# A change to a kernel

A Trainium2 kernel in raw Bass. Each change is traced through the code before it is run; then its result is given, and at the end why.

## The inputs

From the reference program:

~~~python
D_MODEL = 2048
BATCH = 1
SEQ = 256
DEPTH = 2
N_A_LAYERS = DEPTH // 2
N_B_LAYERS = DEPTH - N_A_LAYERS
RWKV_HEAD = 64
RWKV_HEADS = D_MODEL // RWKV_HEAD
D_DECAY_LORA = max(32, int(round(1.8 * D_MODEL ** 0.5 / 32)) * 32)
D_AAA_LORA = max(32, int(round(1.8 * D_MODEL ** 0.5 / 32)) * 32)
D_GATE_LORA = max(32, int(round(0.6 * D_MODEL ** 0.8 / 32)) * 32)
GN_EPS = 64e-5
MOBA_HEAD_DIM = 128
MOBA_HEADS = D_MODEL // MOBA_HEAD_DIM
MOBA_BLOCK = 256
MOBA_TOPK = 3
MOBA_Q_CHUNK = 32
NEG = -1e30
D_FF = ((8 * D_MODEL // 3 + 255) // 256) * 256
ALPHA = (2 * DEPTH) ** 0.25
BETA = (8 * DEPTH) ** -0.25
LN_EPS = 1e-5
kernel_name = "yoco_rwkv7_moba_deepnorm"
_drawn_inputs = setup_inputs
def setup_inputs(seed: int = 0) -> dict:
    key = jax.random.key(seed)
    ks = iter(jax.random.split(key, 40))
    f32 = jnp.float32
    D, F, H, N = D_MODEL, D_FF, RWKV_HEADS, RWKV_HEAD
    A, Bn = N_A_LAYERS, N_B_LAYERS
    HD = MOBA_HEADS * MOBA_HEAD_DIM
    def dense(shape, fan_in, scale=1.0):
        return jax.random.normal(next(ks), shape, f32) * (scale * fan_in ** -0.5)
    def noise(shape, s):
        return jax.random.normal(next(ks), shape, f32) * s
    ratio = jnp.arange(D, dtype=f32) / (D - 1)
    w0_base = -6.0 + 5.0 * ratio ** 0.85 + 0.5
    return {
        "x": jax.random.normal(next(ks), (BATCH, SEQ, D), f32),
        "a_mix": jax.random.uniform(next(ks), (A, 6, D), f32, 0.1, 0.9),
        "a_w_r": dense((A, D, D), D),
        "a_w_k": dense((A, D, D), D),
        "a_w_v": dense((A, D, D), D),
        "a_w_o": dense((A, D, D), D, BETA),
        "a_w0": w0_base[None, :] + noise((A, D), 0.1),
        "a_w1": dense((A, D, D_DECAY_LORA), D, 0.1),
        "a_w2": dense((A, D_DECAY_LORA, D), D_DECAY_LORA, 0.1),
        "a_a0": noise((A, D), 0.1),
        "a_a1": dense((A, D, D_AAA_LORA), D, 0.1),
        "a_a2": dense((A, D_AAA_LORA, D), D_AAA_LORA, 0.1),
        "a_g1": dense((A, D, D_GATE_LORA), D),
        "a_g2": dense((A, D_GATE_LORA, D), D_GATE_LORA),
        "a_k_k": 0.85 + noise((A, D), 0.02),
        "a_k_a": 1.0 + noise((A, D), 0.02),
        "a_r_k": -0.04 + noise((A, H, N), 0.02),
        "a_lnx_w": 1.0 + noise((A, D), 0.02),
        "a_lnx_b": noise((A, D), 0.02),
        "kv_w_k": dense((D, HD), D),
        "kv_w_v": dense((D, HD), D),
        "b_w_q": dense((Bn, D, HD), D),
        "b_w_o": dense((Bn, HD, D), HD, BETA),
        "ffn_w_gate": dense((DEPTH, D, F), D),
        "ffn_w_up": dense((DEPTH, D, F), D),
        "ffn_w_down": dense((DEPTH, F, D), F, BETA),
        "ln1_w": 1.0 + noise((DEPTH, D), 0.02),
        "ln1_b": noise((DEPTH, D), 0.02),
        "ln2_w": 1.0 + noise((DEPTH, D), 0.02),
        "ln2_b": noise((DEPTH, D), 0.02),
    }
def setup_inputs(seed=0):
    import zlib
    import numpy as np
    out = dict(_drawn_inputs(seed))
    spreads = {}
    factors = {'a_w1': 8.0,
     'a_w2': 8.0,
     'a_a0': 5.771,
     'a_a1': 8.0,
     'a_a2': 8.0,
     'a_k_k': 8.0,
     'a_k_a': 8.0,
     'a_r_k': 7.811,
     'a_lnx_w': 8.0,
     'a_lnx_b': 8.0}
    for name, (base, spread) in spreads.items():
        noise = np.random.default_rng([zlib.crc32(name.encode()), seed]).standard_normal(out[name].shape)
        drawn = base * np.exp(spread * noise) if base else spread * noise
        out[name] = __import__('jax').numpy.asarray(drawn.astype(out[name].dtype))
    for name, factor in factors.items():
        out[name] = (out[name] * factor).astype(out[name].dtype)
    return out
~~~

## The kernel

This version passes the check below. Parts that the changes do not touch are left out, as marked.

~~~python
from contextlib import ExitStack
import numpy as np
import concourse.bass as bass
from concourse import mybir
F32 = mybir.dt.float32
F32R = mybir.dt.float32r
ALU = mybir.AluOpType
ACT = mybir.ActivationFunctionType
AX = mybir.AxisListType
P = 128
D = 2048
T = 256
TT = T // P
KT = D // P
NB = 512
NJ = D // NB
FF = 5632
FT = FF // P
FB = FF // NB
# ... lines 20 to 25 stand in the diff
CJ = KT // KC
CF = FT // KC
LR = 96
LG = 256
HD = 64
CHUNK = 64
PAIRS = D // P
GROUPS = PAIRS // 2
# ... lines 34 to 94 left out
PH = {}
_c = _j = 0
for _name, _jobs, _per in (("proj", 10, CJ), ("wo", NJ, CJ), ("up0", 2 * FB, CJ), ("down0", NJ, CF), ("kvq", 12, CJ),
                           ("ao", NJ, CJ), ("up1", 2 * FB, CJ), ("down1", NJ, CF)):
    assert _c % RING == 0 and _j % 2 == 0
    PH[_name] = (_c, _j)
# ... lines 101 to 104 left out
class Count:
    def __init__(self, sem):
        self.sem, self.base, self.n = sem, 0, 0
    def up(self, ins):
        ins.then_inc(self.sem, 1)
# ... lines 110 to 112 left out
    def enter(self, i, per):
        self.start, self.per = self.n, per
        self.base = i * per + self.start
        self.n = 0
    def leave(self, trips):
        assert self.n == self.per, (self.n, self.per)
        self.base, self.n = 0, self.start + trips * self.per
def trunk(nc, x, rows, rwkv_rows, lora, w, consts, ln_rows, y):
    with ExitStack() as ctx:
        def sem(name):
            return ctx.enter_context(nc.semaphore(name))
# ... lines 124 to 136 left out
        raw = sb("raw", [P, RING, KC, NB])
# ... lines 138 to 145 left out
        ident = sb("ident", [P, P])
# ... lines 147 to 153 left out
        common = sb("common", [P, 36 * 256])
        hThi = sb("hThi", [P, FT, T], F32R)
        hTlo = sb("hTlo", [P, FT, T], F32R)
        ps = ctx.enter_context(nc.psum_tensor("ps", [P, 8, NB], F32))
        def carve(base, at, *shape):
            n = int(np.prod(shape))
            v = base[:, at:at + n]
            if len(shape) == 1:
                return v
            names = "abcd"[:len(shape)]
            return v.rearrange(f"p ({' '.join(names)}) -> p {' '.join(names)}", **{q: n for q, n in zip(names[:-1], shape[:-1])})
        KB = 256
# ... lines 166 to 197 left out
        def mask(at, *shape):
            return carve(masks, at - C_TI, *shape)
# ... lines 200 to 212 left out
        g2p = [tmp("rec2", 2, 2 * P) for _ in range(3)]
        E = carve(big, 36 * KB, 2, TT, 2 * P)
        BH = (A_, K_)
        rk = carve(big, 32 * KB, NB)
        ntmp = carve(big, 36 * KB, TT, NB)
        zf = carve(big, 104 * KB + KB // 2, WHOLE * KC, T)
        rawf = raw[:].rearrange("p s k n -> p s (k n)").rearrange("p s (k n) -> p s k n", k=FK)
        H = carve(common, 0, TT, D)
# ... lines 221 to 226 stand in the diff
        spare = alo.rearrange("p (s k m) t -> p s k (m t)", s=RING, k=KC)
        done = carve(held, 0, TT, D)
        done_k = [done[:, t, 0:KC * NB].rearrange("p (k n) -> p k n", k=KC) for t in range(TT)]
        held_hi = [spare[:, 0], spare[:, 2], done_k[0], carve(held, 32 * KB, KC, NB)]
        held_lo = [spare[:, 1], spare[:, 3], done_k[1], done[:, :, KC * NB:KC * NB + NB]]
        Kn = carve(big, 40 * KB, TT, D)
        Vn = carve(big, 56 * KB, TT, D)
        Qn = carve(big, 72 * KB, TT, D)
# ... lines 235 to 239 left out
        raw_landed = [sem(f"raw_landed{s}") for s in range(RING)]
        hi_done, split_done, chunk_used = sem("hi_done"), sem("split_done"), sem("chunk_used")
        bank_free = [sem("bank_free0"), sem("bank_free1")]
        x_in = [sem(f"x_in{b}") for b in range(NX)]
        warm_set = sem("warm_set")
        rows_in, lnrows_in, wa2_in, id_in = (sem(n) for n in ("rows_in", "lnrows_in", "wa2_in", "id_in"))
        lora1_in = [sem(f"lora1_in{q}") for q in range(NP)]
        lora1_step = sem("lora1_step")
        xt_made, xt_copied, xx_done, rows_made = (
            sem(n) for n in ("xt_made", "xt_copied", "xx_done", "rows_made"))
        lmix_done, lora1_made, lora1_copied, ones_set, lora2_made, lora2_copied = (
            sem(n) for n in ("lmix_done", "lora1_made", "lora1_copied", "ones_set", "lora2_made", "lora2_copied"))
        mix_done, mixhi_done, act_ready = sem("mix_done"), sem("mixhi_done"), sem("act_ready")
        dve_step = sem("dve_step")
        masks_in, h0_in, wb_in, cap_in = (sem(n) for n in ("masks_in", "h0_in", "wb_in", "cap_in"))
        cum_made, cum_read, decay_done, nat_done = (sem(n) for n in ("cum_made", "cum_read", "decay_done", "nat_done"))
        pc_made, pc_set = sem("pc_made"), sem("pc_set")
        ix_set, iz_made, iz_set, ixt_made, ixt_set, first_set, moved = (
            sem(n) for n in ("ix_set", "iz_made", "iz_set", "ixt_made", "ixt_set", "first_set", "moved"))
        y_centred, y_squared = sem("y_centred"), sem("y_squared")
        names = ("tr_made arT_set bkT_set g_made g_set av_made av_set uhw_made uhw_set "
                 "post_made s_made s_set y_made y_set")
        lq = [{n: sem(f"lane{s}_{n}") for n in names.split()} for s in range(2)]
        zz_done, idle_set, y_normed, pool_step = (sem(n) for n in ("zz_done", "idle_set", "y_normed", "pool_step"))
        parb_in, parw_in = ([sem(f"{n}{s}") for s in range(2)] for n in ("parb_in", "parw_in"))
        g2_in = [sem(f"g2_in{s}") for s in range(3)]
        bonus_set, last_z = sem("bonus_set"), sem("last_z")
        npar_in, rk_in, sq_asked, sq_done = (sem(n) for n in ("npar_in", "rk_in", "sq_asked", "sq_done"))
        fill_landed = [sem(f"fill_landed{s}") for s in range(RING)]
        fill_used, fill_copied = sem("fill_used"), sem("fill_copied")
        ix_turned, xt_kept = sem("ix_turned"), sem("xt_kept")
        nk_done = sem("nk_done")
        gate_made, gate_kept = sem("gate_made"), sem("gate_kept")
        z_tr, z_tr_done = sem("z_tr"), sem("z_tr_done")
        zt_kept, zhi_done, w_used = sem("zt_kept"), sem("zhi_done"), sem("w_used")
# ... lines 275 to 281 stand in the diff
        block = ctx.enter_context(nc.Block())
        @block.sync
        def _(sp):
            def chunk(c, s, src):
                if not isinstance(c, int) or c >= RING:
                    sp.wait_ge(split_done, c - (RING - 1))
                sp.dma_start(raw[:, s], src.rearrange("(k p) n -> p k n", p=P)).then_inc(raw_landed[s], 16)
            def stream(c0, mats, kt, col):
                for n, m in enumerate(mats):
                    for j in range(kt // KC):
                        c = n * (kt // KC) + j
                        chunk(c0 + c, c % RING, m[j * KC * P:(j + 1) * KC * P, col])
            def stream_first(c0, m, done):
                for ch in range(CJ):
                    rows = m[ch * KC * P:(ch + 1) * KC * P, 0:NB]
                    if c0 + ch in LANDED:
                        s = ch % RING
                        sp.wait_ge(raw_landed[s], (c0 // RING + 1) * 16)
                        sp.wait_ge(chunk_used, done)
                        sp.dma_start(land[:, ch - RING], rows.rearrange("(k p) n -> p k n", p=P)).then_inc(raw_landed[s], 16)
                    else:
                        chunk(c0 + ch, ch % RING, rows)
            def stream_next(c0, m, cs):
                for ch in range(CJ):
                    rows = m[ch * KC * P:(ch + 1) * KC * P, cs]
                    if ch < PLAIN:
                        sp.wait_ge(chunk_used, c0 - CJ + ch + 1)
                        sp.wait_ge(raw_landed[ch], ((c0 + ch) // RING) * 16)
                        sp.dma_start(raw[:, ch], rows.rearrange("(k p) n -> p k n", p=P)).then_inc(raw_landed[ch], 16)
                    else:
                        chunk(c0 + ch, ch % RING, rows)
            def blocks(c0, mats, kt, n, n0=0):
                per = len(mats) * kt // KC
                if per % RING:
                    with sp.Fori(0, n // 2) as i:
# ... lines 317 to 324 stand in the diff
            xv = x[0].rearrange("(t p) d -> p t d", p=P)
            for b in range(NX):
                cs = slice(XPIECES[b] * P, XPIECES[b + 1] * P)
                if b > 1:
                    sp.wait_ge(x_in[b - 2], 16)
                sp.dma_start(xn[:, :, cs], xv[:, :, cs]).then_inc(x_in[b], 16)
            sp.wait_ge(lora1_in[NP - 1], 48)
            stream(0, [w["k"]], KT, slice(0, NB))
# ... lines 333 to 336 left out
            def load_g2(g):
                if g >= 3:
                    sp.wait_ge(gate_made, g - 2)
                sp.dma_start(g2p[g % 3], lora["g2"][:, g * 2 * P:(g + 1) * 2 * P].rearrange("(k p) n -> p k n", p=P)).then_inc(g2_in[g % 3], 16)
            for n in range(LATE * KT // FK):
                if n == RING:
                    sp.wait_ge(chunk_used, PH["wo"][0])
# ... lines 344 to 347 left out
                if n < RING:
                    sp.wait_ge(split_done, PH["wo"][0] - RING + n + 1)
                else:
                    sp.wait_ge(fill_used, n - RING + 1)
                sp.dma_start(rawf[:, s], w["v"][ch * FK * P:(ch + 1) * FK * P, cs].rearrange("(k p) n -> p k n", p=P)).then_inc(fill_landed[s], 16)
            for g in range(3, GROUPS):
                load_g2(g)
            for g in range(WHOLE):
                sp.wait_ge(fill_used, LATE * KT // FK - RING + g + 1)
                sp.dma_start(raw[:, g], w["o"][g * KC * P:(g + 1) * KC * P, 0:NB].rearrange("(k p) n -> p k n", p=P)).then_inc(fill_landed[g], 16)
            for e, (b, ch) in enumerate(ZOUT):
                if e < RING:
                    sp.wait_ge(w_used, e + 1)
                chunk(PH["wo"][0] + e, e % RING, w["o"][ch * KC * P:(ch + 1) * KC * P, b * NB:(b + 1) * NB])
# ... lines 362 to 364 left out
            blocks(PH["up0"][0] + 2 * CJ, [w["gate"][0], w["up"][0]], KT, FB - 1, 1)
            blocks(PH["down0"][0], [w["down"][0]], FT, NJ)
# ... lines 367 to 371 left out
            for e, (b, ch) in enumerate(OUT):
                chunk(PH["ao"][0] + e, e % RING, w["ao"][ch * KC * P:(ch + 1) * KC * P, b * NB:(b + 1) * NB])
# ... lines 374 to 376 left out
            blocks(PH["up1"][0] + 2 * CJ, [w["gate"][1], w["up"][1]], KT, FB - 1, 1)
            blocks(PH["down1"][0], [w["down"][1]], FT, NJ)
            yv = y[0].rearrange("(t p) d -> p t d", p=P)
            for t in range(TT):
                for b in range(NJ):
                    cs = slice(b * NB, (b + 1) * NB)
                    sp.wait_ge(h_done, 3 * TT + t * NJ + b + 1)
                    sp.dma_start(yv[:, t, cs], Zn[:, t, cs]).then_inc(y_out, 16)
            sp.wait_ge(y_out, 16 * TT * NJ)
        @block.gpsimd
        def _(pool):
# ... lines 388 to 482 left out
            lnw = lambda n: ln_rows[n // 2, n % 2].partition_broadcast(P)
            def load_wb(n, ready, value):
                pool.wait_ge(ready, value)
                nc.gpsimd.dma_start(wb, lnw(n)).then_inc(wb_in, 16)
            def root(n, t):
                pool.wait_ge(var_set, n * TT + t + 1)
                nc.gpsimd.tensor_tensor(rstd[:, t:t + 1], var[:, t:t + 1], small[:, 0:1], ALU.pow).then_inc(root_set, 1)
# ... lines 490 to 497 stand in the diff
            nc.gpsimd.dma_start(cap, consts[:, C_CAP:C_END]).then_inc(cap_in, 16)
# ... lines 499 to 504 stand in the diff
                root(3, t)
        def half(n):
            return slice(n * CHUNK, (n + 1) * CHUNK)
        @block.tensor
        def _(pe):
            mm, tr = nc.tensor.matmul, nc.tensor.transpose
            def chunk(c, ch, parity, kt, hi, lo):
                s = (ch + (CF * parity if kt == FT else 0)) % RING
                pe.wait_ge(split_done, c + (ch + 1))
                for k2 in range(KC):
                    k = ch * KC + k2
                    for t in range(TT):
                        o, tok = ps[:, 2 * parity + t, :], slice(t * P, (t + 1) * P)
                        mm(o, hi[:, k, tok], whi[:, s, k2, :], start=(k == 0), stop=False)
                        mm(o, hi[:, k, tok], wlo[:, s, k2, :], start=False, stop=False)
                        last = mm(o, lo[:, k, tok], whi[:, s, k2, :], start=False, stop=(k == kt - 1))
                last.then_inc(chunk_used, 1)
            def job(c, u, parity, kt, hi, lo):
                pe.wait_ge(bank_free[parity], u + 1)
                for ch in range(kt // KC):
                    chunk(c, ch, parity, kt, hi, lo)
            def last_job(c, u, kt, hi, lo):
                per = kt // KC
                kept = 2 * RING if c + per == CHUNKS else RING
                pe.wait_ge(bank_free[1], u + 1)
                for ch in range(per - kept):
                    chunk(c, ch, 1, kt, hi, lo)
                for t in range(TT):
                    tok = slice(t * P, (t + 1) * P)
                    for ch in range(per - kept, per):
                        s = (ch + (CF if kt == FT else 0)) % RING
                        wh, wl = (held_hi[ch - per + kept], held_lo[ch - per + kept]) if ch < per - RING else (whi[:, s], wlo[:, s])
                        if t == 0:
                            pe.wait_ge(split_done, c + ch + 1)
# ... lines 539 to 550 left out
            def first_job(c, u, ready, ready0):
                pe.wait_ge(bank_free[0], u + 1)
                for ch in range(CJ):
                    pe.wait_ge(ready, ready0 + ch + 1)
                    chunk(c, ch, 0, KT, ahi, alo)
            def jobs(c0, j0, n, kt, hi, lo):
                per = kt // KC
                with pe.Fori(0, n // 2) as i:
                    for b in range(2):
                        job(i * (2 * per) + (c0 + b * per), i + j0 // 2, b, kt, hi, lo)
            def x_turned(g):
# ... lines 562 to 564 left out
                for k2 in range(KC):
                    for t in range(TT):
                        k = g * KC + k2
                        last = tr(ps[:, g % 3, k2 * T + t * P:k2 * T + (t + 1) * P], xn[:, t, k * P:(k + 1) * P], ident[:])
# ... lines 569 to 592 left out
            tr(ps[:, 3, 0:6 * KT], rowsn[0:6 * KT], ident[0:6 * KT, 0:6 * KT]).then_inc(rows_made, 1)
# ... lines 594 to 596 left out
            for k in range(KT):
# ... lines 598 to 600 left out
                if k == 1:
                    pe.wait_ge(lnrows_in, 16)
                    pe.wait_ge(bank_free[0], 1)
                    tr(ps[:, 3, 0:P], rowsl, ident[:]).then_inc(rows_made, 1)
            pe.wait_ge(xt_copied, KT // KC)
            for b in range(2):
                pe.wait_ge(bank_free[b], 1)
# ... lines 608 to 620 left out
            def at(g, a, h):
                return (4 * g + 2 * a + h) * HD
            def columns(g, a, h):
                return slice(at(g, a, h), at(g, a, h) + HD)
# ... lines 625 to 629 left out
            def transposes_of(g):
# ... lines 631 to 633 left out
                for a in range(2):
                    for t in range(TT):
                        j = 2 * a + t
                        last = tr(ps[:, 2, j * P:(j + 1) * P], E[:, 0, t, a * P:(a + 1) * P], ident[:])
                last.then_inc(pc_made, 1)
                for a, q in enumerate(lq):
# ... lines 640 to 644 left out
                    for t in range(TT):
                        tr(arT[:, 0, t], KN_[:, t, pairs], ident[:])
                        tr(arT[:, 1, t], R_[:, t, pairs], ident[:])
                    for n in range(2):
                        for t in range(TT):
                            last = tr(bkT[:, n, t], BH[n][:, t, pairs], ident[:])
# ... lines 651 to 742 left out
            def state(g, c, aside=None):
# ... lines 744 to 749 left out
                for a in (1, 0):
# ... lines 751 to 760 left out
                    at = P if c == 1 else P + CHUNK
# ... lines 762 to 794 left out
            def z_turned(g, bank):
# ... lines 796 to 799 left out
                for k2 in range(KC):
                    for t in range(TT):
                        k = g * KC + k2
                        last = tr(ps[:, bank, k2 * T + t * P:k2 * T + (t + 1) * P], R_[:, t, k * P:(k + 1) * P], ident[:])
                last.then_inc(z_tr, 1)
            part = [0]
            def out_parts(n):
                for _ in range(n):
# ... lines 808 to 811 left out
                    last = mm(ps[:, t, :], zf[:, KC * g + k2, t * P:(t + 1) * P], raw[:, g, k2, :], start=(g == 0 and k2 == 0), stop=False)
# ... lines 813 to 885 left out
            for b in range(2):
                pe.wait_ge(bank_free[b], 6)
# ... lines 888 to 920 left out
            def z_chunk(e):
                b, ch = ZOUT[e]
                if ch == 0:
                    pe.wait_ge(bank_free[b], j // 2 + 1)
                pe.wait_ge(z_tr_done, ZMADE[ch])
                pe.wait_ge(split_done, c + e + 1)
# ... lines 927 to 939 left out
            def normed_job(n, name):
                c, j = PH[name]
                def turned(t, b):
# ... lines 943 to 945 left out
                    for k2 in range(4):
                        k = 4 * b + k2
                        last = tr(ps[:, 4 + b, k2 * P:(k2 + 1) * P], Zn[:, t, k * P:(k + 1) * P], ident[:])
                    last.then_inc(ln_tr, 1)
                def plain(t, ch):
                    tok = slice(t * P, (t + 1) * P)
                    pe.wait_ge(ln_aff, (n * TT + t) * CJ + ch + 1)
                    pe.wait_ge(raw_landed[ch], (c // RING + 1) * 16)
                    for k2 in range(KC):
                        k = ch * KC + k2
                        last = mm(ps[:, t, :], hF[:, k, tok], raw[:, ch, k2, :], start=(k == 0), stop=False)
# ... lines 957 to 960 left out
                pe.wait_ge(bank_free[0], j // 2 + 1)
# ... lines 962 to 964 left out
                    turned(1, b)
                for ch in range(PLAIN):
                    plain(1, ch)
                for ch in range(PLAIN, CJ):
                    pe.wait_ge(ln_hi, n * CJ + ch - PLAIN + 1)
                    chunk(c, ch, 0, KT, ahi, alo)
                pe.wait_ge(ln_hi, (n + 1) * CJ)
                job(c + CJ, j // 2, 1, KT, ahi, alo)
# ... lines 973 to 990 stand in the diff
                for ch in range(CF):
# ... lines 992 to 999 stand in the diff
            normed_job(1, "kvq")
            jobs(PH["kvq"][0] + 2 * CJ, PH["kvq"][1] + 2, 6, KT, ahi, alo)
            c, j = PH["kvq"][0] + 2 * NJ * CJ, PH["kvq"][1] + 2 * NJ
            job(c, j // 2, 0, KT, ahi, alo)
            def heads_tr(i):
                pe.wait_ge(bank_free[i // 2 % 2], (j + i // 2) // 2 + 2)
                if i >= 2:
                    pe.wait_ge(pt_set, i - 1)
                for h in range(2):
                    hs = slice((2 * i + h) * P, (2 * i + h + 1) * P)
                    for n in range(4):
                        last = tr(ps[:, 4 + h, n * P:(n + 1) * P], (Qn, Kn)[n // 2][:, n % 2, hs], ident[:])
# ... lines 1012 to 1021 left out
            def probs_tr(i):
# ... lines 1023 to 1025 left out
                for h in range(2):
                    for n in range(3):
                        last = tr(ps[:, 4 + h, n * P:(n + 1) * P], Sm[i % 2][:, h, n * P:(n + 1) * P], ident[:])
# ... lines 1029 to 1041 left out
            def out_chunk(e):
                b, ch = OUT[e]
                if ch == 0:
                    pe.wait_ge(bank_free[b], PH["ao"][1] // 2 + 1)
                pe.wait_ge(olo_set, ch + 1)
                pe.wait_ge(split_done, PH["ao"][0] + e + 1)
# ... lines 1048 to 1055 left out
            def linear(p, n):
                b, ch = p // 2 + 1, p % 2 * 4 + n
                if ch == 0:
                    pe.wait_ge(bank_free[b % 2], (j + b) // 2 + 1)
                chunk(c + b * CJ, ch, b % 2, KT, ahi, alo)
# ... lines 1061 to 1091 left out
        def _(act):
            A = nc.scalar.activation
            def split_hi(c, u, n):
                for ch in range(n):
                    s = (c + ch if isinstance(c, int) else ch) % RING
                    act.wait_ge(raw_landed[s], ((c + ch) // RING + 1 if isinstance(c, int) else u + ch // RING + 1) * 16)
                    src = raw[:, s]
                    if isinstance(c, int) and c + ch in LANDED:
                        src = land[:, LANDED[c + ch]]
                        act.wait_ge(chunk_used, c + ch - LANDED[c + ch] - RING)
                    elif not isinstance(c, int) or c + ch >= RING:
                        act.wait_ge(chunk_used, c + (ch - RING + 1))
                    nc.scalar.copy(whi[:, s], src).then_inc(hi_done, 1)
            nc.scalar.dma_start(ident[:], consts[:, C_ID:C_ID + P]).then_inc(id_in, 16)
            nc.scalar.dma_start(rowsn[0:6 * KT], rows).then_inc(rows_in, 16)
            nc.scalar.dma_start(rowsl, ln_rows.rearrange("a b n (k p) -> (a b n k) p", p=P)).then_inc(lnrows_in, 16)
            for g in range(KT // KC):
                act.wait_ge(xt_made, g + 1)
                nc.scalar.copy(xT[:, g * KC:(g + 1) * KC, 1:T + 1], ps[:, g % 3, :].rearrange("p (k t) -> p k t", k=KC)).then_inc(xt_copied, 1)
                if g == 0:
                    act.wait_ge(rows_made, 1)
                    nc.scalar.copy(mixT[:], ps[:, 3, 0:6 * KT]).then_inc(bank_free[0], 1)
                elif g == 3:
                    act.wait_ge(rows_made, 2)
                    nc.scalar.copy(lnT[:], ps[:, 3, 0:P]).then_inc(bank_free[1], 1)
            split_hi(0, 0, RING - 1)
            A(nsmall[:, 1:2], ident[:, 0:1], ACT.Tanh)
# ... lines 1119 to 1122 left out
            A(hw[0:LR], ps[0:LR, 4, 0:T], ACT.Tanh).then_inc(lora1_copied, 1)
            act.wait_ge(lora1_made, 2)
            nc.scalar.copy(ha[0:LR], ps[0:LR, 5, 0:T]).then_inc(lora1_copied, 1)
            A(nsmall[:, 0:1], ident[:, 0:1], ACT.Sigmoid)
            act.wait_ge(lora1_made, 3)
            for m in range(2):
                A(hg[:, m], ps[:, 6 + m, 0:T], ACT.Sigmoid).then_inc(lora1_copied, 1)
            for n in range(2 * NJ):
                act.wait_ge(lora2_made, n + 1)
                dst = (L_, A_)[n // NJ][:, :, (n % NJ) * NB:(n % NJ + 1) * NB]
                A(dst, ps[:, LORA_BANKS[n % 3]:LORA_BANKS[n % 3] + 2, :], ACT.Sigmoid).then_inc(lora2_copied, 1)
                operand_hi(0, n)
            split_hi(RING - 1, 0, 1)
            def project(c0, n, dst, col=0):
                with act.Fori(0, n // 2) as i:
                    for b in range(2):
                        split_hi(i * (2 * CJ) + (c0 + b * CJ + RING), i * (2 * CJ // RING) + (c0 + b * CJ + RING) // RING, CJ)
                        act.wait_ge(chunk_used, i * (2 * CJ) + (c0 + (b + 1) * CJ))
                        nc.scalar.copy(dst[:, :, bass.ds(i * (2 * NB) + (col + b * NB), NB)], ps[:, 2 * b:2 * b + 2, :]).then_inc(bank_free[b], 1)
            def decays(g):
# ... lines 1143 to 1147 left out
                A(E[:, 0], ci, ACT.Exp)
                A(E[:, 1], ci, ACT.Exp, scale=-1.0).then_inc(cum_read, 1)
            def own_decays(g):
                cs = slice(g * 2 * P, (g + 1) * 2 * P)
                A(L_[:, :, cs], L_[:, :, cs], ACT.Exp, scale=DECAY).then_inc(decay_done, 1)
            def evacuate(c0, b, dst):
                act.wait_ge(chunk_used, c0 + (b + 1) * CJ)
                nc.scalar.copy(dst[:, :, b * NB:(b + 1) * NB], ps[:, 2 * (b % 2):2 * (b % 2) + 2, :]).then_inc(bank_free[b % 2], 1)
            def square(n):
                act.wait_ge(sq_asked, n + 1)
                A(ntmp, KN_[:, :, n * NB:(n + 1) * NB], ACT.Square).then_inc(sq_done, 1)
            def project_first(n, dst, squares):
                for b in range(NJ - 1 if n < 2 else SOLID):
                    c = (n * NJ + b) * CJ + RING
                    split_hi(c, c // RING, RING)
                    if b in squares:
                        square(squares[b])
                    if n < 2 or b < SOLID - 1:
                        split_hi(c + RING, c // RING + 1, RING)
# ... lines 1167 to 1170 left out
                if n < 2:
                    c = (n * NJ + NJ - 1) * CJ + RING
                    for g in range(CJ):
                        split_hi(c + g, (c + g) // RING, 1)
# ... lines 1175 to 1181 left out
            act.wait_ge(bank_free[0], 6)
            act.wait_ge(bank_free[1], 6)
# ... lines 1184 to 1223 left out
            def squares(g):
                act.wait_ge(y_centred, g + 1)
                A(y_sq, R_[:, :, g * 2 * P:(g + 1) * 2 * P], ACT.Square).then_inc(y_squared, 1)
# ... lines 1227 to 1312 left out
            split_hi(c, 0, 1)
            split_hi(c + 1, 0, 1)
            squares(GROUPS - 1)
            z_hi(6, z_bank(6))
            split_hi(c + 2, 0, 1)
            for g in range(WHOLE):
                z_hi(g, zf[:, KC * g:KC * (g + 1)])
            split_hi(c + 3, 0, 10)
            z_hi(7, z_bank(5))
            split_hi(c + 13, 0, len(ZOUT) + (NJ - 2) * CJ - 13)
            def quiet_jobs(c0, n, kt):
                per = kt // KC
                with act.Fori(0, n // 2 - 1) as i:
                    split_hi(i * (2 * per) + (c0 + RING), i * (2 * per // RING) + (c0 + RING) // RING, 2 * per)
                c = c0 + (n - 2) * per + RING
                split_hi(c, c // RING, 2 * per - RING)
            def norm_affine(n, c0):
                def affine(t):
                    for b in range(NJ):
                        act.wait_ge(ln_tr, (n * TT + t) * NJ + b + 1)
                        for k2 in range(4):
                            k = 4 * b + k2
                            ins = A(hF[:, k, t * P:(t + 1) * P], ps[:, 4 + b, k2 * P:(k2 + 1) * P], ACT.Identity,
# ... lines 1336 to 1343 left out
            def held_out():
                act.wait_ge(bank_free[0], (PH["down1"][1] + NJ - 2) // 2 + 2)
                for ch in range(CHUNKS - 2 * RING, CHUNKS):
                    s, late = ch % RING, ch >= CHUNKS - RING
                    act.wait_ge(raw_landed[s], (ch // RING + 1) * 16)
                    if late:
                        act.wait_ge(chunk_used, ch - 2 * RING + 1)
                    nc.scalar.copy(whi[:, s] if late else held_hi[ch - CHUNKS + 2 * RING], raw[:, s]).then_inc(hi_done, 1)
            def ffn(layer):
# ... lines 1353 to 1360 stand in the diff
                split_hi(c0 + RING + CJ, c0 // RING + 1 + CJ // RING, CJ)
                act.wait_ge(h_done, (1 if layer == 0 else 3) * TT)
                with act.Fori(0, FB - 1) as i:
# ... lines 1364 to 1378 stand in the diff
            c = PH["kvq"][0]
            split_hi(c + RING, c // RING + 1, CJ + 6)
            act.wait_ge(h_done, 2 * TT)
            for b in range(2):
                if b == 1:
                    split_hi(c + RING + CJ + 6, 0, 2)
                act.wait_ge(chunk_used, c + (b + 1) * CJ)
                nc.scalar.copy(Kn[:, :, b * NB:(b + 1) * NB], ps[:, 2 * b:2 * b + 2, :]).then_inc(bank_free[b], 1)
# ... lines 1387 to 1389 left out
            def keep_q(b):
                act.wait_ge(chunk_used, q0 + (b + 1) * CJ)
                nc.scalar.copy(Qn[:, :, b * NB:(b + 1) * NB], ps[:, 2 * (b % 2):2 * (b % 2) + 2, :]).then_inc(bank_free[b % 2], 1)
            def probs(i):
                sm, mx = Sm[i % 2], asm[i % 2]
                act.wait_ge(nm_set, i + 1)
                for h in range(2):
                    A(sm[:, h, 0:P], sm[:, h, 0:P], ACT.Exp, bias=mx[:, 0, 0, h:h + 1], scale=SCALE, accum_out=mx[:, 1, 0, h:h + 1])
                    last = A(sm[:, h, P:3 * P], sm[:, h, P:3 * P], ACT.Exp, bias=mx[:, 0, 1, h:h + 1], scale=SCALE, accum_out=mx[:, 1, 1, h:h + 1])
# ... lines 1399 to 1412 left out
            A(nsmall[:, 0:1], rstd[:, 0:1], ACT.Exp)
            split_hi(q0 + RING, 0, CJ)
            keep_q(0)
            for p in range(STEPS):
                ahead = q0 + CJ + 4 * p + RING
                split_hi(ahead, 0, 1)
                if p == 5:
                    hand_over(0)
                split_hi(ahead + 1, 0, 1)
# ... lines 1422 to 1425 left out
                split_hi(ahead + 2, 0, 1)
# ... lines 1427 to 1431 left out
                split_hi(ahead + 3, 0, 1)
# ... lines 1433 to 1437 left out
            split_hi(c, 0, 2)
            keep_pt(STEPS - 1)
            split_hi(c + 2, 0, 1)
            keep_out(STEPS - 1)
            split_hi(c + 3, 0, NJ * CJ - 8 - RING - 3)
# ... lines 1443 to 1446 left out
        def _(dve):
# ... lines 1448 to 1464 left out
            def split_lo(c, n, s0=0):
                for ch in range(n):
                    s = (s0 + ch) % RING
                    dve.wait_ge(hi_done, c + (ch + 1))
                    src = land[:, LANDED[c + ch]] if isinstance(c, int) and c + ch in LANDED else raw[:, s]
                    V.tensor_tensor(wlo[:, s], src, whi[:, s].bitcast(F32), ALU.subtract).then_inc(split_done, 1)
# ... lines 1471 to 1477 left out
            for k in range(KT):
                if k % KC == 0:
                    dve.wait_ge(xt_copied, k // KC + 1)
                    V.tensor_tensor(xxT[:, k:k + KC], xT[:, k:k + KC, 0:T], xT[:, k:k + KC, 1:T + 1], ALU.subtract).then_inc(xx_done, 1)
                    dve.wait_ge(xx_done, k // KC + 1)
                if k == 0:
                    dve.wait_ge(bank_free[0], 1)
# ... lines 1485 to 1489 left out
            split_lo(0, RING - 1)
# ... lines 1491 to 1499 left out
            def tail(n, g):
                dve.wait_ge(mixhi_done, n * (KT // KC) + g + 1)
                V.tensor_tensor(alo[:, g * KC:(g + 1) * KC], xxT[:, g * KC:(g + 1) * KC] if n == 2 else mtmp[:, g % 2],
                                ahi[:, g * KC:(g + 1) * KC].bitcast(F32), ALU.subtract).then_inc(act_ready, 1)
            def normalise(n, part):
# ... lines 1505 to 1513 left out
                if part == 0:
                    dve.wait_ge(bank_free[n % 2], 2 + n // 2)
# ... lines 1516 to 1526 left out
                elif part == 2:
                    then(V.scalar_tensor_tensor(out=ntmp, in0=b_, scalar=1.0, in1=k_a, op0=ALU.subtract, op1=ALU.mult))
# ... lines 1529 to 1532 left out
            def bonus(n):
                cs = slice(n * NB, (n + 1) * NB)
                dve.wait_ge(bank_free[n % 2], 4 + n // 2)
# ... lines 1536 to 1543 left out
            def quiet(c0, n, kt=KT):
                per = kt // KC
                with dve.Fori(0, n // 2) as i:
                    split_lo(i * (2 * per) + (c0 + RING), 2 * per)
            def splits(c0, b, asides, n=4):
                for part in range(n):
                    split_lo(c0 + b * CJ + RING + 2 * part, 2, 2 * part % RING)
# ... lines 1551 to 1554 left out
            def splits_and_mix(n, m):
                for g in range(CJ):
                    split_lo(n * NJ * CJ - CJ + RING + g, 1, g % RING)
# ... lines 1558 to 1566 left out
            split_lo(RING - 1, 1, RING - 1)
# ... lines 1568 to 1617 left out
            def state(g, c):
                at = P if c == 1 else P + CHUNK
                for a in (1, 0):
                    q = lq[a]
                    dve.wait_ge(q["s_made"], 2 * g + c)
                    V.tensor_scalar(S[:, a, c], ps[:, 4 + 2 * a + c % 2, at:at + CHUNK], PC[:, g % 3, a, c:c + 1], None,
                                    ALU.mult).then_inc(q["s_set"], 1)
            def group_norm(i, part):
# ... lines 1626 to 1636 left out
                elif part == 1:
                    V.tensor_tensor(heads(yv), heads(yv), per_head(gsm[:, 1]), ALU.subtract).then_inc(y_centred, 1)
# ... lines 1639 to 1703 left out
            def z_lo(g, src):
                k = slice(g * KC, (g + 1) * KC)
                dve.wait_ge(zhi_done, ZMADE[g])
                V.tensor_tensor(alo[:, k], src, ahi[:, k].bitcast(F32), ALU.subtract).then_inc(z_tr_done, 1)
# ... lines 1708 to 1719 left out
            split_lo(c, 1)
            group_norm(GROUPS - 1, 0)
            group_norm(GROUPS - 1, 1)
            split_lo(c + 1, 1, 1)
            z_lo(6, z_bank(6))
            split_lo(c + 2, 1, 2)
            for g in range(WHOLE):
                z_lo(g, zf[:, KC * g:KC * (g + 1)])
            for n in range(2, 6):
                split_lo(c + n + 1, 1, (n + 1) % RING)
                group_norm(GROUPS - 1, n)
            dve.wait_ge(y_normed, GROUPS)
            split_lo(c + 7, 1, 7 % RING)
            finish(GROUPS - 1)
            split_lo(c + 8, 5)
            z_lo(7, z_bank(5))
            def residual(c0, kt, n):
                per = kt // KC
                done = [c0 + (b + 1) * per for b in range(NJ)]
# ... lines 1739 to 1745 stand in the diff
                for b in range(NJ):
                    for ch in range(at, ends[b]):
                        s = ch % RING
                        e = ch - CHUNKS + 2 * RING
                        wh, wl = (held_hi[e], held_lo[e]) if 0 <= e < RING else (whi[:, s], wlo[:, s])
                        dve.wait_ge(hi_done, ch + 1)
                        V.tensor_tensor(wl, raw[:, s], wh.bitcast(F32), ALU.subtract).then_inc(split_done, 1)
                    at = ends[b]
# ... lines 1754 to 1759 left out
                    V.scalar_tensor_tensor(out=Zn[:, :, cs], in0=H[:, :, cs], scalar=ALPHA, in1=ps[:, 2 * (b % 2):2 * (b % 2) + 2, :],
                                           op0=ALU.mult, op1=ALU.add).then_inc(bank_free[b % 2], 1)
                    dve.wait_ge(bank_free[b % 2], (c_jobs[n] + b) // 2 + 2)
                    for t in range(TT):
                        V.bn_stats(stats[:, t, b, :], Zn[:, t, cs])
            def last_block(c0, kt, n, t):
# ... lines 1766 to 1774 left out
                elif t == 0:
                    ins.then_inc(split_done, 1)
                    dve.wait_ge(split_done, c_next + 1)
                else:
                    ins.then_inc(bank_free[1], 1)
                    dve.wait_ge(bank_free[1], (c_jobs[n] + NJ - 1) // 2 + 2)
                ins = V.bn_stats(stats[:, t, NJ - 1, :], Zn[:, t, cs])
                if c_next < CHUNKS and t:
                    ins.then_inc(split_done, 1)
                    dve.wait_ge(split_done, c_next + PLAIN)
# ... lines 1785 to 1788 left out
            def centred(n, t, b):
# ... lines 1790 to 1792 left out
                V.tensor_scalar(Zn[:, t, cs], Zn[:, t, cs], mv[:, t, 0:1], rstd[:, t:t + 1], ALU.subtract, ALU.mult).then_inc(xhat_done, 1)
            def split_act(n, g):
# ... lines 1795 to 1797 left out
                V.tensor_tensor(alo[:, k], hF[:, k], ahi[:, k].bitcast(F32), ALU.subtract).then_inc(ln_hi, 1)
            def norm(n, c_prev, kt, c0):
# ... lines 1800 to 1803 left out
                for ch in range(PLAIN, RING):
                    dve.wait_ge(raw_landed[ch], (c0 // RING + 1) * 16)
                    dve.wait_ge(chunk_used, c0 + ch - RING + 1)
                    then(V.tensor_copy(whi[:, ch], raw[:, ch]))
                split_lo(c0 + PLAIN, 1, PLAIN)
                split_act(n, PLAIN)
                split_lo(c0 + RING - 1, 1, RING - 1)
                split_act(n, RING - 1)
                for g in range(RING, CJ):
                    split_act(n, g)
                    split_lo(c0 + g, 1, g % RING)
# ... lines 1815 to 1824 left out
            def natural_and_split(n, c0):
                c = c0 + CJ
                for t in range(TT):
                    for j in range(2):
                        split_lo(c, 2, c % RING)
                        natural(n, t, j)
                        c += 2
                split_lo(c, c0 + RING + 2 * CJ - c, c % RING)
            def ffn(layer):
                c0, j0 = PH[f"up{layer}"]
                u0 = layer * FB
                def multiply(c_end, up_seen):
# ... lines 1837 to 1846 stand in the diff
                    multiply(c, i + (j0 // 2 + 2))
                    split_lo(c + RING, CJ)
# ... lines 1849 to 1855 stand in the diff
            ffn(0)
            residual(PH["down0"][0], FT, 1)
            norm(1, PH["down0"][0], FT, PH["kvq"][0])
            natural_and_split(1, PH["kvq"][0])
            quiet(PH["kvq"][0] + 2 * CJ, 6)
            q0 = PH["kvq"][0] + 2 * NJ * CJ
            def ahead(at):
                split_lo(q0 + at + RING, 1, at % RING)
# ... lines 1864 to 1885 left out
            def out_lo(i):
                dve.wait_ge(ohi_set, i + 1)
                V.tensor_tensor(alo[:, 2 * i:2 * i + 2], okept[:, i] if i < KEPT else ps[:, 6:8, 0:T],
                                ahi[:, 2 * i:2 * i + 2].bitcast(F32), ALU.subtract).then_inc(olo_set, 1)
            split_lo(q0 + RING, CJ)
            dve.wait_ge(cap_in, 16)
            for p in range(STEPS):
                at = CJ + 4 * p
                keep_qkt(p)
                ahead(at)
                if p == 5:
                    out_lo(0)
                ahead(at + 1)
                if p == 5:
                    out_lo(1)
                ahead(at + 2)
# ... lines 1902 to 1905 left out
                ahead(at + 3)
# ... lines 1907 to 1919 left out
            for t in range(TT):
                last_block(PH["down1"][0], FT, 3, t)
                for b in range(NJ):
                    cs = slice(b * NB, (b + 1) * NB)
                    V.scalar_tensor_tensor(out=Zn[:, t, cs], in0=Zn[:, t, cs], scalar=mv[:, t, 0:1], in1=wb_last[:, 0, cs],
                                           op0=ALU.subtract, op1=ALU.mult).then_inc(xhat_done, 1)
# ... lines 1926 to 1932 left out
def kernel(**inputs):
# ... lines 1934 to 1943 left out
    rows = give("mix_rows", i["a_mix"][0].reshape(6 * KT, P))
# ... lines 1945 to 1947 left out
    w = {"r": give("w_r", i["a_w_r"][0]), "k": give("w_k", i["a_w_k"][0]), "v": give("w_v", i["a_w_v"][0]), "o": give("w_o", i["a_w_o"][0]),
         "kv_k": give("kv_k", i["kv_w_k"]), "kv_v": give("kv_v", i["kv_w_v"]), "q": give("w_q", i["b_w_q"][0]), "ao": give("w_ao", i["b_w_o"][0]),
         "gate": give("w_gate", i["ffn_w_gate"]), "up": give("w_up", i["ffn_w_up"]), "down": give("w_down", i["ffn_w_down"])}
# ... lines 1951 to 1953 left out
    trunk(nc, x, rows, rwkv_rows, lora, w, c, ln, y)
    return run(nc, [arrays], core_ids=[0]).results[0]["y"]
~~~

## The check

Each version is built for the chip and then run in the instruction-level simulator with its race detector on. The run must end, and the outputs must be finite and agree with the reference within bounds. A version can fail by a data race, a semaphore race, a deadlock, NaN or inf, wrong values, a read of memory that it has not written, or a refusal by the build. The simulator fills memory that was never written with NaN and refuses most reads of bytes that still belong to an earlier tile.

## Change 1, to the kernel above

~~~diff
--- before.py
+++ after.py
@@ -20,6 +20,7 @@
 KC = 2
 RING = 4
 PLAIN = 2
+BEHIND = 8
 SOLID = 2
 FK = 4
 FU = FK * 2
@@ -221,6 +222,8 @@
         Zn = carve(common, 16 * KB, TT, D)
         hF = carve(a2t, KT * T, KT, T)
         gtmp = carve(common, 32 * KB, TT, NB)
+        hB = carve(common, 16 * KB, 16, TT, 32)
+        hR = carve(common, 20 * KB, 4, 4, TT, 32)
         wb = carve(big, 40 * KB, 2, D)
         wb_last = carve(a2t, 0, 2, D)
         land = carve(big, 88 * KB, PLAIN, KC, NB)
@@ -275,7 +278,7 @@
         tile_done = sem("tile_done")
         var_set, root_set, half_set = (sem(n) for n in ("var_set", "root_set", "half_set"))
         xhat_done, ln_tr, ln_aff, ln_hi, h_done = (sem(n) for n in ("xhat_done", "ln_tr", "ln_aff", "ln_hi", "h_done"))
-        h_tr, hhi_done, hlo_done = (sem(n) for n in ("h_tr", "hhi_done", "hlo_done"))
+        h_blocked, h_landed, hhi_done, hlo_done = (sem(n) for n in ("h_blocked", "h_landed", "hhi_done", "hlo_done"))
         qk_tr, qkt_set, s_made, nm_set, p_set, p_normed, pt_made, pt_set, o_made, o_kept, ohi_set, olo_set, s_read = (
             sem(n) for n in ("qk_tr", "qkt_set", "s_made", "nm_set", "p_set", "p_normed", "pt_made", "pt_set", "o_made", "o_kept", "ohi_set", "olo_set", "s_read"))
         y_out = sem("y_out")
@@ -317,8 +320,10 @@
                         for b in range(2):
                             for j in range(kt // KC):
                                 c = b * (kt // KC) + j
-                                chunk(i * (2 * per) + (c0 + c), c % RING,
-                                      mats[0][j * KC * P:(j + 1) * KC * P, bass.ds(i * (2 * NB) + (n0 + b) * NB, NB)])
+                                rows = mats[0][j // 2 * 4 * P:(j // 2 + 1) * 4 * P, bass.ds(i * (2 * NB) + (n0 + b) * NB, NB)]
+                                sp.wait_ge(split_done, i * (2 * per) + (c0 + c) - (RING - 1))
+                                sp.dma_start(raw[:, c % RING], rows.rearrange("(p k) n -> p k n", k=4)[:, j % 2 * KC:(j % 2 + 1) * KC]
+                                             ).then_inc(raw_landed[c % RING], 16)
                 else:
                     with sp.Fori(0, n) as i:
                         stream(i * per + c0, mats, kt, bass.ds(i * NB + n0 * NB, NB))
@@ -490,8 +495,15 @@
             load_wb(0, z_tr, KT // KC)
             nc.gpsimd.memset(small[:, 0:1], -0.5).then_inc(half_set, 1)
             pool.wait_ge(half_set, 1)
+            def turn_hidden(i):
+                pool.wait_ge(h_blocked, i + 1)
+                for a in range(4):
+                    for q in range(4):
+                        nc.gpsimd.dma_start(hR[32 * q:32 * (q + 1), a], hB[32 * a:32 * (a + 1), 4 * q:4 * (q + 1)]).then_inc(h_landed, 16)
             for t in range(TT):
                 root(0, t)
+            for i in range(FB):
+                turn_hidden(i)
             root(1, 0)
             load_wb(1, chunk_used, PH["kvq"][0])
             root(1, 1)
@@ -499,6 +511,8 @@
             load_wb(2, qk_tr, STEPS)
             for t in range(TT):
                 root(2, t)
+            for i in range(FB, 2 * FB):
+                turn_hidden(i)
             pool.wait_ge(chunk_used, PH["down1"][0])
             nc.gpsimd.dma_start(wb_last, lnw(3)).then_inc(wb_in, 16)
             for t in range(TT):
@@ -973,18 +987,10 @@
             def ffn(layer):
                 c0, j0 = PH[f"up{layer}"]
                 u0 = layer * FB
-                def h_transposes(i):
-                    pe.wait_ge(bank_free[1], i + (j0 // 2 + 2 - u0))
-                    for f in range(4):
-                        for t in range(TT):
-                            last = tr(ps[:, 4 + f // 2, (f % 2) * T + t * P:(f % 2) * T + (t + 1) * P], gtmp[:, t, f * P:(f + 1) * P], ident[:])
-                    last.then_inc(h_tr, 1)
                 normed_job(2 * layer, f"up{layer}")
                 with pe.Fori(0, FB - 1) as i:
                     job(i * (2 * CJ) + (c0 + 2 * CJ), i + (j0 // 2 + 1), 0, KT, ahi, alo)
-                    h_transposes(i + u0)
                     job(i * (2 * CJ) + (c0 + 3 * CJ), i + (j0 // 2 + 1), 1, KT, ahi, alo)
-                    pe.wait_ge(hlo_done, i + (u0 + 1))
                 c, j = PH[f"down{layer}"]
                 pe.wait_ge(hlo_done, u0 + FB - 1)
                 pe.wait_ge(bank_free[0], j // 2 + 1)
@@ -992,8 +998,6 @@
                     if ch == CF - KC:
                         pe.wait_ge(hlo_done, u0 + FB)
                     chunk(c, ch, 0, FT, hThi, hTlo)
-                    if ch == 1:
-                        h_transposes(u0 + FB - 1)
                 job(c + CF, j // 2, 1, FT, hThi, hTlo)
                 last_two(c + 2 * CF, j + 2, FT, hThi, hTlo)
             ffn(0)
@@ -1353,8 +1357,9 @@
                 c0, _ = PH[f"up{layer}"]
                 u0 = layer * FB
                 def hidden_hi(i, f0):
-                    act.wait_ge(h_tr, i + 1)
-                    A(hThi[:, f0, :], ps[:, 4:6, :].rearrange("p a (k t) -> p (a k) t", k=2), ACT.Copy).then_inc(hhi_done, 1)
+                    act.wait_ge(h_landed, i * 256 + 256)
+                    A(hThi[:, f0, :].rearrange("p f (t a j) -> p f t a j", t=TT, a=4), hR.rearrange("p a f t j -> p f t a j"),
+                      ACT.Copy).then_inc(hhi_done, 1)
                 split_hi(c0 + RING, c0 // RING + 1, CJ)
                 act.wait_ge(chunk_used, c0 + CJ)
                 A(gtmp, ps[:, 0:2, :], ACT.Silu).then_inc(bank_free[0], 1)
@@ -1364,15 +1369,15 @@
                     c = i * (2 * CJ) + (c0 + 2 * CJ)
                     u = i * (2 * CJ // RING) + (c0 + 2 * CJ) // RING
                     split_hi(c + RING, u + 1, CJ)
-                    act.wait_ge(h_tr, i + (u0 + 1))
+                    act.wait_ge(h_blocked, i + (u0 + 1))
                     act.wait_ge(chunk_used, c + CJ)
                     A(gtmp, ps[:, 0:2, :], ACT.Silu).then_inc(bank_free[0], 1)
                     hidden_hi(i + u0, bass.ds(i * 4, 4))
                     split_hi(c + (RING + CJ), u + (1 + CJ // RING), CJ)
                 c = PH[f"down{layer}"][0] + RING
-                split_hi(c, c // RING, 1)
+                split_hi(c, c // RING, BEHIND)
                 hidden_hi(u0 + FB - 1, slice((FB - 1) * 4, FB * 4))
-                split_hi(c + 1, c // RING, NJ * CF - RING - 1 - layer * 2 * RING)
+                split_hi(c + BEHIND, c // RING, NJ * CF - RING - BEHIND - layer * 2 * RING)
             norm_affine(0, PH["up0"][0])
             ffn(0)
             norm_affine(1, PH["kvq"][0])
@@ -1739,7 +1744,7 @@
                 if n in (0, 2):
                     order = (ZOUT, OUT)[n // 2]
                     done = [c0 + 1 + max(e for e, (b, _) in enumerate(order) if b == 0)] + [c0 + len(order) + m * per for m in range(3)]
-                at = c0 + RING + {0: 9, 1: 1, 2: 2 * CJ - RING, 3: 1}[n]
+                at = c0 + RING + {0: 9, 1: BEHIND, 2: 2 * CJ - RING, 3: BEHIND}[n]
                 ends = [n + RING for n in done[:3]] + done[3:]
                 if n in (0, 2):
                     ends[0] -= 1
@@ -1837,10 +1842,15 @@
                     dve.wait_ge(bank_free[0], up_seen)
                     dve.wait_ge(chunk_used, c_end)
                     V.tensor_tensor(gtmp, gtmp, ps[:, 2:4, :], ALU.mult).then_inc(bank_free[1], 1)
+                    dve.wait_ge(bank_free[1], up_seen)
+                    for t in range(TT):
+                        last = V.transpose(hB[:, :, t], gtmp[:, t].rearrange("p (q i f) -> p q f i", q=4, f=4))
+                    last.then_inc(h_blocked, 1)
                 def hidden_lo(i, f0):
                     dve.wait_ge(hhi_done, i + 1)
-                    V.tensor_tensor(hTlo[:, f0, :], ps[:, 4:6, :].rearrange("p a (k t) -> p (a k) t", k=2),
-                                    hThi[:, f0, :].bitcast(F32), ALU.subtract).then_inc(hlo_done, 1)
+                    V.tensor_tensor(hTlo[:, f0, :].rearrange("p f (t a j) -> p f t a j", t=TT, a=4), hR.rearrange("p a f t j -> p f t a j"),
+                                    hThi[:, f0, :].bitcast(F32).rearrange("p f (t a j) -> p f t a j", t=TT, a=4),
+                                    ALU.subtract).then_inc(hlo_done, 1)
                 natural_and_split(2 * layer, c0)
                 with dve.Fori(0, FB - 1) as i:
                     c = i * (2 * CJ) + (c0 + 2 * CJ)
@@ -1849,7 +1859,7 @@
                     hidden_lo(i + u0, bass.ds(i * 4, 4))
                     split_lo(c + (RING + CJ), CJ)
                 multiply(c0 + FB * 2 * CJ, j0 // 2 + FB + 1)
-                split_lo(PH[f"down{layer}"][0] + RING, 1)
+                split_lo(PH[f"down{layer}"][0] + RING, BEHIND)
                 hidden_lo(u0 + FB - 1, slice((FB - 1) * 4, FB * 4))
             residual(PH["wo"][0], KT, 0)
             norm(0, PH["wo"][0], KT, PH["up0"][0])
~~~

### Trace

1. Hunks in order.
- Constant `BEHIND = 8`.
- Views `hB` and `hR` of `common`, 1024 elements per partition each.
- `h_tr` is replaced by `h_blocked` and `h_landed`.
- In `blocks`, the `per % RING` branch takes weight rows four per partition.
- Pool gains `turn_hidden`: 16 SBUF-to-SBUF DMAs per FFN block, 11 blocks per layer.
- PE loses `h_transposes` (PSUM banks 4 and 5) and the `hlo_done` wait inside its loop.
- ACT `hidden_hi` reads `hR`, its Silu waits on `h_blocked`, and 8 chunks are split ahead of the last hidden block.
- `residual` starts at `BEHIND` for n = 1 and 3.
- DVE `multiply` transposes `gtmp` into `hB`, `hidden_lo` reads `hR`, and 8 chunks are split before the last one.

2. Placement. KB is 256 elements. `hB` is 16·2·32 = 1024 elements at 4096..5119. `hR` is 4·4·2·32 = 1024 at 5120..6143. `gtmp` is 8192..9215, the end of `common` (36·256 = 9216). `H` is 0..4095. Both new views lie inside `Zn` (4096..8191), so the question is whether `Zn` is live during an FFN.

3. `Zn` before the FFN. PE reads it in `turned`, ahead of the last matmuls of `normed_job`. DVE calls `natural_and_split` before the first `multiply`, and `multiply` waits `dve.wait_ge(chunk_used, c_end)`, which covers those PE transposes. The body of `natural` is left out, but it is called on DVE and precedes the first product, and the first `V.transpose` stands behind `multiply`'s wait on `bank_free[1]` for that product, which covers the earlier DVE instructions. The Pool writes of `hR` wait for `h_blocked`, which comes later still.

4. `Zn` after the FFN. `residual` writes `Zn[:, :, cs]` on DVE after the last `hidden_lo`. That instruction waits `hhi_done` for the last block, and ACT gave that only after `act.wait_ge(h_landed, i * 256 + 256)`. All DMA reads of `hB`, DMA writes of `hR` and the ACT read of `hR` are therefore finished, while the remaining read of `hR` is DVE's own: it increments `hlo_done`, PE waits for that at chunk 20 of the first down job, and `residual` writes `Zn` only after waiting for that job's `chunk_used`. The overlap with `Zn` is harmless at both ends.

5. Does the data come out in the right place? The DVE transpose works in independent 32x32 blocks, as the Trainium skill's VectorE page says. With the input view `p q f i`, feature n = 128q + 4i + f, so `hB[32a+i, 4q+f, t, j]` = h(token 128t+32a+j, feature 128q+4i+f). The DMA puts partitions 32a.. of `hB` into `hR[32q.., a]`, so `hR[32q+i, a, f, t, j]` holds feature 4(32q+i)+f = 4p+f. `hidden_hi` writes it to `hThi[:, 4·block+f, 128t+32a+j]`. K tile 4J+f thus holds features 512J+4p+f.

6. The weights. Chunk j takes rows from `j // 2 * 4 * P`, viewed `(p k)` with k=4, at `j % 2 * KC`. Chunk 0 gives 4p+0 and 4p+1 for K tiles 0 and 1; chunk 1 gives 4p+2, 4p+3; chunk 21 gives 512·10+4p+2 and +3 for tiles 42 and 43. All agree with step 5. Only down has per = 22, not a multiple of 4; up has 16 and a single KT matrix has 8. The inlined wait and increment repeat `chunk` for a non-integer c, the slot being b·22+j mod 4 as before. `last_two` and the held copies take chunks by position, so the row order travels with them.

7. Counts of `h_landed`. Each block adds 16·16 = 256. Block 0 waits 256, block 5 waits 1536, block 21 waits 5632: always the full total. Can block i+1 increments meet block i's wait? They need `h_blocked` i+2, given by DVE only after `hidden_lo(i)`, which waits `hhi_done`, which follows ACT's wait on `h_landed`. No partial count can pass.

8. Reuse between trips. DVE trip i runs `multiply`, splits, `hidden_lo(i)`, splits. Overwriting `hB` in trip i+1 follows `hidden_lo(i)`, hence follows the landed DMAs. `hR` is overwritten after `h_blocked` i+2, after both its readers. `gtmp` is refilled by Silu only after `act.wait_ge(h_blocked, i + (u0 + 1))`. The increment sits on the second transpose only; VectorE is strict FIFO, so its completion covers t=0.

9. The read-after-write of `gtmp` within DVE. The product increments `bank_free[1]`, then `dve.wait_ge(bank_free[1], up_seen)`. Before job j0+1 that semaphore stands at j0/2+1; after block 0's product it is j0/2+2, exactly `up_seen` at i=0. The last call passes j0/2+12, the count for block 10. The VectorE page warns that same-engine order alone is not safe; this wait supplies the rest.

10. Removed PE waits. `h_transposes` waited on `bank_free[1]` to read `gtmp`, and that reader is gone. The loop's `hlo_done` wait protected PSUM banks 4 and 5 against the next transposes, also gone. The jobs still wait on `bank_free`. The down jobs keep `hlo_done` at u0+10 before chunk 0 and u0+11 at chunk 20; tiles 40..43, in chunks 20 and 21, are block 10.

11. Could the tail deadlock? ACT splits down chunks 4..11; chunk 11 needs `chunk_used` for chunk 7, which PE reaches with tiles up to 15 of finished blocks. DVE gives `h_blocked` for block 10 before its own 8 splits. Pool has turned it without waiting on anything else, because `root(1, 0)` comes after the turns. Then `hidden_hi`, `hidden_lo`, and residual at c0+12. PE holds splits through chunk 11 and needs block 10 only at chunk 20. ACT's remainder is 88-4-8 = 76 chunks from c0+12, ending at c0+88; layer 1 stops 8 earlier for `held_out`. Nothing is skipped or done twice.

12. In the loop, PE up job i+1 may need `hidden_lo(i)` for its later chunks. That chain is multiply(i), Pool, ACT, DVE. ACT reaches it after gate job i+1, whose chunks DVE splits before `hidden_lo(i)`. No cycle. In layer 1 Pool turns follow `root(2, t)`, which precedes the FFN.

13. Operands. The DMAs move 32 partitions through dim 0 with 256 contiguous elements, both ends F32. The transpose output has free dims 16,32 and its input 4,4,32: equal counts, unequal shape; the skill does not say that shapes must match. `hidden_lo` names four free dims, and the skill names the tensor_tensor layout as three 3-D patterns. Does it fit? In `hR`, f steps 64 and t steps 32 with count 2, so they merge to one dim of step 32, count 8; with a (256,4) and j (1,32) three remain. The `hThi` and `hTlo` sides are contiguous. The pattern is expressible; whether the builder merges it is not printed.

14. Weighing. No data race, count error or permutation error was found. The riskiest new accesses are `hB` and `hR` over `Zn`, closed by the waits of steps 3 and 4. The residual doubt is a builder refusal of the transpose shapes or the four-dim view. The forecast is a pass.

Verdict before the run: it passes the check (chance of passing: 80 in 100).

### Result

The version passed the check. It also gave the right result on a Trainium2 chip.

## Why change 1 passed

A near version deadlocked:

~~~text
DeadlockException: Deadlock detected!
simulate(): machine quiescent with 31 timeline(s) still parked — deadlock:
  core 0 I-13468: parked on SemWait { wait: SyncWait { sync_type: semaphore, id: 100, ant_name: Some("raw_landed0"), wait_mode: sem_ge_reg, wait_value: None, wait_reg: Some("Activation_tmp_13464") }, receive_overhead_ns: 4 }
  core 0 I-16353: parked on SemWait { wait: SyncWait { sync_type: semaphore, id: 108, ant_name: Some("bank_free1"), wait_mode: sem_ge_reg, wait_value: None, wait_reg: Some("DVE_tmp_16350") }, receive_overhead_ns: 7 }
[cut]
~~~

From that version to this one:

~~~diff
--- before.py
+++ after.py
@@ -1843,5 +1843,5 @@
                     dve.wait_ge(chunk_used, c_end)
                     V.tensor_tensor(gtmp, gtmp, ps[:, 2:4, :], ALU.mult).then_inc(bank_free[1], 1)
-                    dve.wait_ge(bank_free[1], up_seen + 1)
+                    dve.wait_ge(bank_free[1], up_seen)
                     for t in range(TT):
                         last = V.transpose(hB[:, :, t], gtmp[:, t].rearrange("p (q i f) -> p q f i", q=4, f=4))
~~~

The easiest place to break is the new self-wait in `multiply`. `gtmp` is rewritten by the product and at once read by `V.transpose` on the same engine, and the VectorE skill page says program order does not make that read safe. `dve.wait_ge(bank_free[1], up_seen)` supplies the order, and its value must be exact.

Job j0+1 starts with `bank_free[1]` at j0/2+1. The product's own `.then_inc(bank_free[1], 1)` makes it j0/2+2, which is `up_seen` in trip 0. The last call passes j0/2+12, its count for block 10.

The near version waits for `up_seen + 1`. During an FFN the printed code gives that next increment only in the next `multiply`, behind this wait on the same queue, so DVE waits for itself from the first trip. The message shows it: a DVE register wait on `bank_free1`. The Activation wait on `raw_landed0` is likely a consequence: SP reloads a slot only after `split_done`, which the stopped DVE no longer gives. The rule comes from the code's counts, and the message agrees.

The values line up too. `hB[32a+i, 4q+f, t, j]` lands as feature 4p+f, matching the `(p k)` weight rows.

The trace in hindsight. The forecast was right. Step 9 decided it: it counted `bank_free[1]` from j0/2+1 to j0/2+2 and matched `up_seen`, the value the near version gets wrong by one. Steps 5 and 6 close the layout, and steps 7, 8 and 11 close the counts (256 per block, 5632 at block 21, 76 chunks left) and the reuse of `hB` and `hR`. 

The pass settles the doubts of step 13: the build took the transpose with unequal view shapes and the four-dim `hR` view, and the chip run gave the right result. Step 3 leaned on the unprinted body of `natural`, and step 6 on the unprinted `last_two`. Step 14 named the `Zn` overlap as riskiest; the near run failed at step 9's wait.

To carry over. When a change adds a wait on a semaphore that the same queue increments, count its value before and after the producing instruction for the first and last trip: one too high waits for an increment that stands behind the wait itself.
